# A change to a kernel

A Trainium2 kernel in raw Bass. Each change is traced through the code before it is run; then its result is given, and at the end why.

## The inputs

From the reference program:

~~~python
D_MODEL = 1024
BATCH = 1
SEQ = 256
DEPTH = 1
EPS = 1e-6
NEG = -1e30
A_HEADS = 8
A_KV_HEADS = 2
A_HEAD_DIM = 64
WINDOW = 128
BLOCK = 128
N_BUCKETS = 32
MAX_DISTANCE = 128
B_HEADS = 8
Q_LORA = 384
KV_LORA = 256
NOPE_DIM = 64
ROPE_DIM = 32
V_DIM = 64
ROPE_THETA = 10000.0
A_WIDTH = A_HEADS * A_HEAD_DIM
B_WIDTH = B_HEADS * V_DIM
MIX_WIDTH = A_WIDTH + B_WIDTH
IN_SPLITS = (A_WIDTH, A_KV_HEADS * A_HEAD_DIM, A_KV_HEADS * A_HEAD_DIM, Q_LORA, KV_LORA, ROPE_DIM)
IN_WIDTH = sum(IN_SPLITS)
N_EXPERTS = 16
EXPERT_FF = 1024
CAPACITY_FACTOR = 2
DEPTH_2 = 2
N_MIXERS = 2
S5_GROUP = 16
S5_GROUPS = D_MODEL // S5_GROUP
S5_STATE = 64
S5_CHUNK = 128
DT_MIN = 1e-3
DT_MAX = 1e-1
FOX_HEADS = 16
FOX_HEAD_DIM = D_MODEL // FOX_HEADS
Q_BLOCK = 128
FGATE_B_LO = 2.0
FGATE_B_HI = 6.0
D_FF = 2816
CONV_W = 3
N_S5 = (DEPTH_2 + 1) // 2
N_FOX = DEPTH_2 // 2
_drawn_inputs = setup_inputs
def setup_inputs(seed=0):
    out = dict(first_inputs(seed))
    for name, value in second_inputs(seed + 1).items():
        if name != "x":
            out[name + "_2"] = value
    return out
def setup_inputs(seed=0):
    import zlib
    import numpy as np
    out = dict(_drawn_inputs(seed))
    spreads = {}
    factors = {'a_sink': 8.0,
     'norm_g_2': 8.0,
     'ada_b_2': 5.599,
     's5_lam_re_2': 64.0,
     's5_lam_im_2': 64.0,
     's5_log_dt_2': 64.0,
     's5_b_re_2': 64.0,
     's5_b_im_2': 64.0,
     's5_c_re_2': 64.0,
     's5_c_im_2': 64.0,
     'ffn_conv_b_2': 8.0,
     'final_g_2': 32.78}
    for name, (base, spread) in spreads.items():
        noise = np.random.default_rng([zlib.crc32(name.encode()), seed]).standard_normal(out[name].shape)
        drawn = base * np.exp(spread * noise) if base else spread * noise
        out[name] = __import__('jax').numpy.asarray(drawn.astype(out[name].dtype))
    for name, factor in factors.items():
        out[name] = (out[name] * factor).astype(out[name].dtype)
    return out
~~~

## The kernel

This version passes the check below. Parts that the changes do not touch are left out, as marked.

~~~python
from contextlib import ExitStack
import concourse.bass as bass
import numpy as np
from concourse import mybir
F32 = mybir.dt.float32
I32 = mybir.dt.int32
F32R = mybir.dt.float32r
ALU = mybir.AluOpType
ACT = mybir.ActivationFunctionType
AX = mybir.AxisListType
ds = bass.ds
P = 128
# ... lines 13 to 15 left out
NC = D // P
# ... lines 17 to 22 left out
BANK = 512
# ... lines 24 to 41 left out
DFF = 2816
NF = DFF // P
# ... lines 44 to 50 stand in the diff
    for name, n in [("ln1", 8), ("ln2", 8), ("cq", 3), ("ckv", 2), ("outg", 8), ("norm", 32), ("s5d", 8),
                    ("convw", 2 * 3 * NF), ("convb", 2 * NF), ("adab", LAYERS * 24), ("c", 8), ("lre", PAIRS),
# ... lines 53 to 58 left out
CONST = {"ident": (0, 128), "anti": (128, 128), "mask": (256, 256), "sel4": (512, 32), "sel1": (544, 1),
# ... lines 60 to 62 left out
def constants():
# ... lines 64 to 71 left out
    part("sel4")[p, p % 32] = 1
    part("sel1")[::32] = 1
# ... lines 74 to 95 left out
def weight_plan():
    order, slot_of, nth, before, high_slot = [], {}, {}, {}, {}
# ... lines 98 to 114 left out
    load("ada", 1)
    load("qkvb", 2)
    load("ada", ADA_FIRST - 2)
    load("w_o", 2, apart=True)
    load("ada", 1)
    load("expert", SLOTS, NE)
    load("s5", 2, apart=True)
    load("ada", 8, to=4)
    load("s5", 1, apart=True, to=0)
    load("ada", 2, to=2)
    load("s5", 1, apart=True, to=4)
    load("ada", 2, to=2)
# ... lines 127 to 134 left out
def released(name, i):
    if name == "w_in":
        return "z_mm", 2 * (i + 1)
    if name == "ada":
        return "ada_mm", i + 1
# ... lines 140 to 151 left out
ADA_FIRST = 12
SPLIT_TURNS = (1, 3, 4, 5, 6, 7)
ADA_AT = [((2 * c,), (2 * c + 1,)) for c in range(6)] + [((12,), ()), ((), ())]
def build(nc, x, cons, cols, rows, relb, wrt, wff, bf16z, w_in, w_qb, w_kvb, w_o, w_gate, w_up, w_down, ada_w,
          s5_in, s5_glu, s5_out, braw, craw, fox_in, fox_out, up0, dn0, up1, dn1, final_g, out):
    order, slot_of, nth_of, before, high_slot = weight_plan()
    line_dram = nc.dram_tensor("bias_line", [AH, BANK], F32).ap()
    with ExitStack() as ctx:
        def sb(name, shape, dt=F32):
            return ctx.enter_context(nc.sbuf_tensor(name, shape, dt))
        sems = {}
        def S(name):
            if name not in sems:
                sems[name] = ctx.enter_context(nc.semaphore(name))
            return sems[name]
        ps = ctx.enter_context(nc.psum_tensor("ps", [P, 8, BANK], F32))
        with nc.sbuf_tensor("ring", [P, SLOTS, SLOT], F32) as ring:
            pass
        ringr = sb("ring_parts", [P, SLOTS, SLOT], F32R)
        X = sb("X", [P, NT, D])
        with nc.sbuf_tensor("XH", [P, 2 * NT * D], F32) as XH:
            pass
        XHr = sb("XH_parts", [P, 2 * NT * D], F32R)
# ... lines 175 to 177 left out
        kc = sb("kc", [P, CONST["all"][1]])
        pc = sb("pc", [P, COLS["all"][1]])
        pr = sb("pr", [P, ROWS["all"][1]])
        rb = sb("rb", [BUCKETS + 1, AH])
        wr = sb("wr", [P, NC, NE])
        wf = sb("wf", [P, NC, FH])
        zb = sb("zb", [1, BANK], mybir.dt.bfloat16)
# ... lines 185 to 191 stand in the diff
        warm = sb("warm", [P, 1])
        adaS = sb("adaS", [P, 2, BANK])
# ... lines 194 to 196 left out
        SPLIT = sb("W_parts", [P, WN], F32R)
# ... lines 198 to 204 left out
        def K(name, rows_=P):
            a, n = CONST[name]
            return kc[0:rows_, a:a + n]
# ... lines 208 to 211 left out
        def CC(name):
            a, n = COLS[name]
            return pc[:, a:a + n]
# ... lines 215 to 217 left out
        ident = K("ident")
# ... lines 219 to 234 left out
        ss13 = sb("ss13", [P, NT, 13])
        rs13 = sb("rs13", [P, NT, 13])
        ss24 = sb("ss24", [P, NT, 24])
        rs24 = sb("rs24", [P, NT, 24])
        krot = sb("krot", [P, NT, ROPE])
        rt = PT_[:, 0:512].rearrange("p (k h d) -> p k h d", k=4, h=8)
        UNITS = 8
        mx = sb("mx", [P, UNITS, 8])
        ngm = sb("ngm", [P, UNITS, 8])
        den = sb("den", [P, UNITS, 8])
        rin = sb("rin", [P, UNITS, 8])
        snk = sb("snk", [P, 2, 8])
# ... lines 247 to 262 left out
        br_ = adaS[:, :, :].rearrange("p k (r c) -> p k r c", c=S5C)
# ... lines 264 to 275 left out
        lg = sb("lg", [P, NT, NE])
        aff = sb("aff", [P, NT, NE])
        posT = sb("posT", [P, NT, NE])
        rmx = sb("rmx", [P, 4, NT])
        m8 = sb("m8", [NE, 8])
        mag = sb("mag", [P, PAIRS])
        mag4 = sb("mag4", [P, PAIRS])
# ... lines 283 to 317 left out
        GB = adaS[:, :, :].rearrange("p b n -> p (b n)")
# ... lines 319 to 338 left out
        Fc = sb("Fc", [P, NT, FH])
# ... lines 340 to 342 left out
        def apart_high(act, n):
            name = APART[n]
            act.wait_ge(filled_sem[slot_of[name]], filled_at(*name))
            act.activation(ringr[:, high_slot[name], :], ring[:, slot_of[name], :], ACT.Copy
# ... lines 347 to 393 left out
        def _(sp):
# ... lines 395 to 426 left out
            for name, i in order:
# ... lines 428 to 431 left out
                elif name == "ada":
                    load(begin(name, i), SLOT, block(ada_w, i))
                elif name == "qkvb":
                    load(begin(name, i), (3 * 768, 2 * 1024)[i], (w_qb, w_kvb)[i])
                elif name == "w_o":
                    load(begin(name, i), SLOT, block(w_o, i))
                elif name == "expert" and i == 0:
# ... lines 439 to 441 left out
                elif name == "s5":
                    load(begin(name, i), SLOT, block((s5_in, s5_glu, s5_out)[i // 2], i % 2))
                elif name == "up0" and i == 0:
# ... lines 445 to 447 left out
                elif name == "fox":
                    load(begin(name, i), SLOT, block(fox_in, i) if i < 6 else block(fox_out, i - 6))
                elif name == "up1" and i == 0:
# ... lines 451 to 458 left out
        def _(pe):
            def filled(name, i, more=0):
                s = slot_of[name, i]
                pe.wait_ge(filled_sem[s], filled_at(name, i, more))
                return ring[:, s, :]
            def mm(o, l, r, a, z_, **kw):
                return pe.matmul(o, l, r, start=a, stop=z_, skip_group_check=True, **kw)
# ... lines 466 to 485 left out
            def first_ready(k):
                pe.wait_ge(S("ht_act"), k + 1)
# ... lines 488 to 512 stand in the diff
                else:
# ... lines 514 to 517 left out
            def rows_by_parts(name, i, lh, ll, banks, sem, turned=None):
                wh, wl = parts(name, i)
                for t in range(NT):
                    for c in range(NC):
                        if turned is not None and t == 0 and c == NC // 2:
                            second_ready(turned)
                        for j, (l, w) in enumerate(((lh, wh), (ll, wh), (lh, wl))):
                            last = mm(ps[:, banks[t], :], l[:, c, t * P:t * P + P], w[:, c, :], c + j == 0,
                                      c == NC - 1 and j == 2)
                    last.then_inc(S(sem), 1)
            def features(name, i, rh, rl, banks, sem, second_half=None, turned=None):
                wh, wl = parts(name, i)
                for f in range(4):
                    for c in range(NC):
# ... lines 532 to 535 left out
                        for j, (w, h) in enumerate(((wh, rh), (wl, rh), (wh, rl))):
                            last = mm(ps[:, banks[f // 2], (f % 2) * T:(f % 2) * T + T],
# ... lines 538 to 540 left out
            def gate_rows(layer, banks):
                for c in range(NC):
                    last = mm(ps[:, banks[c // 4], (c % 4) * P:(c % 4) * P + P],
                              mod[:, layer, 16 + c:17 + c].to_broadcast([P, P]), ident, True, True)
# ... lines 545 to 548 left out
            for n, (_, w) in enumerate(Z_COLS):
                wz = filled("w_in", n)[:, 0:NC * w].rearrange("p (c n) -> p c n", c=NC)
                for t in range(NT):
                    for c in range(NC):
                        last = mm(ps[:, 2 * n + t, 0:w], HT[:, c, t * P:t * P + P], wz[:, c, 0:w], c == 0, c == 7)
                    last.then_inc(S("z_mm"), 1)
                if n == 0:
# ... lines 556 to 562 stand in the diff
            for t in range(NT):
                for h in range(AH):
# ... lines 565 to 568 left out
            for t in range(NT):
                for g in range(AKV):
# ... lines 571 to 577 stand in the diff
                    pe.wait_ge(S("qa_copied"), 1)
                for t in range(NT):
                    o = (j % 2) * T + t * P
                    last = pe.transpose(ps[:, (5, 6, 0)[j // 2], o:o + P], z[:, t, Z_CQ + j * P:Z_CQ + j * P + P],
# ... lines 582 to 588 stand in the diff
            for t in range(NT):
                for n in range(2):
                    for c in range(3):
# ... lines 592 to 598 stand in the diff
                for n in range(2):
                    if t == 1 and n == 1:
                        pe.wait_ge(S("qkv_copied"), 1)
                    for c in range(2):
# ... lines 603 to 616 stand in the diff
                t = g // 2 % 2
                for h in range(4 * (g % 2), 4 * (g % 2) + 4):
# ... lines 619 to 621 left out
            def scores(s):
                u, t, half, n = half_unit(s)
                for h in range(4 * (s % 2), 4 * (s % 2) + 4):
                    o = score(h, n)
                    if u < 2:
                        mm(o, qTa[0:AD, h, t * P:t * P + P], kTa[0:AD, h // 4, :], True, False)
                        last = mm(o, K("anti"), Lb[:, h, P * (1 - t):P * (1 - t) + T], False, True)
                    elif u < 4:
                        last = mm(o, qTb[0:BQ, h, t * P:t * P + P], kTb[0:BQ, h, :], True, True)
                    else:
                        f, r = (8 * half + h) // 2, h % 2
                        last = mm(o, fqT[64 * r:64 * r + 64, f, t * P:t * P + P],
# ... lines 634 to 646 left out
            def outputs(g):
# ... lines 648 to 652 left out
                for hh in range(2):
                    h = 2 * (g % 4) + hh
                    for kb in range(n // P):
                        if u < 2:
                            v = z[:, kb, Z_V + AD * (h // 4):Z_V + AD * (h // 4) + AD]
                        elif u < 4:
# ... lines 659 to 663 left out
                        last = mm(ps[:, 6, 64 * h:64 * h + 64], pt[:, g % 2, o:o + P], v, kb == 0,
                                  kb == n // P - 1)
                last.then_inc(S("pv_mm"), 1)
            def attention(first, between):
                scores(first)
                scores(first + 1)
                for s in range(first, first + 8):
                    turn_probs(2 * s)
                    turn_probs(2 * s + 1)
                    if s < first + 6:
                        scores(s + 2)
# ... lines 675 to 704 stand in the diff
                    last = mm(ps[:, 4, t * NE:t * NE + NE], HT[:, c, t * P:t * P + P], wr[:, c, :], c == 0, c == 7)
            last.then_inc(S("logits_mm"), 1)
# ... lines 707 to 711 left out
            for t in range(NT):
                last = pe.transpose(ps[:, 6, t * NE:t * NE + NE], aft[0:NE, 5, t * P:t * P + P],
                                    K("ident")[0:NE, 0:NE])
# ... lines 715 to 717 left out
            for c in range(NC):
                if c == 7:
                    pe.wait_ge(S("xe_copied"), 1)
                for t in range(NT):
                    for part in (xgh, xgl):
                        last = mm(ps[:, c % 7, :], part[:, t * D + c * P:t * D + c * P + P], GallR[:, t, :],
# ... lines 724 to 730 stand in the diff
                def grouped(j, lhs, bank, first):
                    w = filled("expert", j, i * 2 + b).rearrange("p (c n) -> p c n", c=4)
                    for n in range(2):
                        for c in range(4):
                            last = mm(ps[32 * c:32 * c + 32, bank + n, :], lhs[:, c, :],
                                      w[:, c, BANK * n:BANK * n + BANK], first, not first,
                                      tile_position=(0, 32 * c))
# ... lines 738 to 746 left out
                for s_, (src, sem) in enumerate(((Gs, "g_copied"), (Us, "u_copied"))):
                    pe.wait_ge(S(sem), at(1, 1))
                    for f in range(NC):
                        last = mm(ps[:, 4, s_ * T + f * CAP:s_ * T + f * CAP + CAP], src[:, f * P:f * P + P],
                                  K("sel4"), True, True)
# ... lines 752 to 756 left out
                if b:
                    pe.wait_ge(S("table_ready"), i + 1)
                    for k in range(2):
                        for n in range(SL):
                            o = (k * SL + n) * S5P
                            last = mm(ps[:, 7, o:o + S5P], Bx[:, k, n, :], K("sel64"), True, True)
                    for q in range(4):
                        for k in range(2):
                            last = mm(ps[32 * q:32 * q + 32, 4, 0:SL * S5C], Bx[:, k, 0, 32 * q:32 * q + 32],
                                      OW[:, q, k, 0:SL, :].rearrange("p n c -> p (n c)"), k == 0, k == 1,
                                      tile_position=(0, 32 * q))
# ... lines 768 to 770 left out
                for n in range(2):
                    for t in range(NT):
                        mm(ps[:, 2 * n + t, :], ScT[:, t * P:t * P + P], Ys[:, BANK * n:BANK * n + BANK],
# ... lines 774 to 785 left out
            def bu(ct):
# ... lines 787 to 789 left out
                for k in range(2):
                    for n in range(SL):
                        for q in range(4):
                            r = slice(32 * q, 32 * q + 32)
                            last = mm(ps[:, q, k * TJ:k * TJ + TJ], Bst[r, ct % 2, k, n, :],
                                      uP[r, ct, SL - 1 - n, :], n == 0, n == SL - 1, tile_position=(32 * q, 0))
                last.then_inc(S("bu_mm"), 1)
            def near(ct):
                pe.wait_ge(S("near_ready"), 2 * ct + 2)
                if ct >= 2:
                    pe.wait_ge(S("y_copied"), ct - 1)
                for n in range(SL):
                    w = (SL - n) * TJ
                    mm(ps[:, 4 + ct % 2, n * TJ:T], Kx[:, ct % 2, n, :], uT[:, ct, 0:w], n == 0, False)
            def far(ct):
                pe.wait_ge(S("st_ready"), 2 * ct + 2)
                pe.wait_ge(S("rot_out"), ct + 1)
                for n in range(SL):
                    for k in range(2):
                        for q in range(4):
                            last = mm(ps[32 * q:32 * q + 32, 4 + ct % 2, n * TJ:n * TJ + TJ],
                                      Cst[:, ct % 2, q, k * SL + n, :], xst[:, ct % 2, q, k, 0:TJ], False, k == 1,
# ... lines 812 to 821 stand in the diff
                for k in ADA_AT[ct][0]:
                    ada_step(k)
                if ct + 1 < NC:
                    bu(ct + 1)
                for k in ADA_AT[ct][1]:
# ... lines 827 to 833 stand in the diff
            for i in range(2):
                features("s5", 2 + i, XNr, yl, (2 * i, 2 * i + 1), "glu_mm", None if i else "y_low")
# ... lines 836 to 839 left out
            def ffn(k, turned):
                turn(turned)
                for b in range(4, 8):
                    mm(ps[:, b, :], zb[0:1, 0:P], zb[0:1, :], True, False)
                def up(i, b, first=False):
                    pe.wait_ge(S("up_low"), i * 2 + (NF * k + b + 1))
                    for a in range(2):
                        for c in range(NC):
                            if first and a == 0 and c == NC // 2:
                                second_ready(turned)
                            for j, (w, h) in enumerate(((uh, HTh), (ul, HTh), (uh, HTl))):
                                last = mm(ps[:, b, a * T:a * T + T], w[:, b, a, c * P:c * P + P], h[:, c, :],
                                          c + j == 0, c == NC - 1 and j == 2)
                    last.then_inc(S("up_mm"), 1)
                def down(i, b, closing=False):
                    pe.wait_ge(S("down_low"), i * 2 + (NF * k + b + 1))
                    pe.wait_ge(S("g_ready"), i * 2 + (NF * k + b + 1))
                    for n in range(2):
                        for t in range(NT):
                            for g, w in ((gh, dh), (gl, dh), (gh, dl)):
                                last = mm(ps[:, 4 + 2 * n + t, :], g[:, b, t * P:t * P + P],
# ... lines 861 to 866 left out
                def closed(b):
                    mm(ps[:, b, :], zb[0:1, 0:P], zb[0:1, :], False, True).then_inc(S("ffn_mm"), 1)
# ... lines 869 to 887 left out
            for c in range(NC):
                last = mm(ps[0:FH, 4, 0:T], wf[:, c, :], HT[:, c, :], c == 0, c == NC - 1)
# ... lines 890 to 895 left out
            for t in range(NT):
                last = pe.transpose(ps[:, 5, t * FH:t * FH + FH], ft[0:FH, 0, t * P:t * P + P],
                                    K("ident")[0:FH, 0:FH])
            last.then_inc(S("F_turned"), 1)
            for j in range(FH // 2):
                if j >= 2:
                    pe.wait_ge(S("nf_ready"), j - 1)
                for h in range(2):
                    last = mm(ps[:, 6 + j % 2, h * T:h * T + T],
                              K("ident")[0:FH, 2 * j + h:2 * j + h + 1].to_broadcast([FH, P]), ft[0:FH, 1, :],
# ... lines 906 to 918 left out
        def _(act):
# ... lines 920 to 928 left out
            def root(k, before, value, scaled=True):
# ... lines 930 to 935 left out
                if scaled:
                    act.wait_ge(S("rs_ready"), k + 1)
                    for half, done in ((0, "xn_first1"), (1, "xn_normed1")):
                        a = slice(half * BANK, half * BANK + BANK)
                        act.activation(XN[:, 1, a], X[:, 1, a], ACT.Copy, scale=rs[:, 1:2]).then_inc(S(done), 1)
            def features_in(k, scale, bias, split=None):
                for c in range(4):
                    act.wait_ge(S("xn_turned"), 4 * k + c // 2 + 1)
                    last = act.activation(HT[:, c, :], ps[:, c // 2, (c % 2) * T:(c % 2) * T + T],
                                          ACT.Identity if bias else ACT.Copy,
                                          **({"bias": bias(c)} if bias else {}), scale=scale(c) if scale else 1.0)
                if split:
                    own(last)
                    act.wait_ge(S("xn_turned"), 4 * k + 4)
                    last = act.activation(split[0][:, 0:4, :], HT[:, 0:4, :], ACT.Copy)
                last.then_inc(S("ht_act"), 1)
# ... lines 952 to 965 stand in the diff
                scale = float(BQ) ** -0.5 if 2 <= u < 4 else 1.0
                if s >= 2:
# ... lines 968 to 973 left out
                    act.activation(snk[:, u, :], snk[:, u, :], ACT.Exp).then_inc(S("sink_exp"), 1)
            act.wait_ge(S("ident_loaded"), 16)
# ... lines 976 to 982 stand in the diff
                    act.activation(rs13[:, :, 0:10], ss13[:, :, 0:10], ACT.Sqrt).then_inc(S("z_std"), 1)
                for t in range(NT):
                    act.wait_ge(S("z_mm"), 2 * n + t + 1)
                    act.activation(z[:, t, a:a + w], ps[:, 2 * n + t, 0:w], ACT.Copy).then_inc(S("z_copied"), 1)
                if n == 0:
                    act.wait_ge(S("line_mm"), 1)
                    act.activation(lineS[:, 0:LINE], ps[0:AH, 6, 0:LINE], ACT.Copy).then_inc(S("line_copied"), 1)
# ... lines 990 to 992 left out
            act.dma_start(Lb[:, :, :], bass.AP(line_dram.tensor, 0, [[1, P], [BANK, AH], [1, 384]])
# ... lines 994 to 1012 stand in the diff
                    act.activation(rs24[:, :, 0:16], ss24[:, :, 0:16], ACT.Sqrt).then_inc(S("qkv_std"), 1)
                act.wait_ge(S("qkv_mm"), g + 1)
                t, n = g // 2 % 2, g % 2
                if g < 4:
                    act.activation(qb[:, t, 384 * n:384 * n + 384], ps[:, g, 0:384],
                                   ACT.Copy).then_inc(S("qkv_copied"), 1)
# ... lines 1019 to 1026 stand in the diff
                act.wait_ge(S("qb_turned"), g + 1)
                t, h = g // 2, 4 * (g % 2)
# ... lines 1029 to 1062 stand in the diff
            act.activation(xgh, XNf, ACT.Copy).then_inc(S("rows_high"), 1)
            act.wait_ge(S("logit_max"), 1)
# ... lines 1065 to 1068 left out
            for c in range(NC):
                act.wait_ge(S("xe_mm"), c + 1)
                act.activation(xeA[:, c, :], ps[:, c % 7, :], ACT.Copy, scale=C("ln2", c)
                               ).then_inc(S("xe_copied"), 1)
            def expert(i, b):
# ... lines 1074 to 1076 left out
                act.activation(Gs.rearrange("p (b n) -> p b n", b=2), ps[:, 0:2, :],
                               ACT.Copy).then_inc(S("g_copied"), 1)
                act.wait_ge(S("sct_mm"), at(1, 1))
                act.activation(ScT[:, :], ps[:, 7, 0:T], ACT.Copy).then_inc(S("sct_copied"), 1)
                act.wait_ge(S("sum_mm"), at(1, 1))
                act.activation(sT[:, :], ps[:, 4, 0:T], ACT.Silu).then_inc(S("silu_done"), 1)
                act.wait_ge(S("expert_mm"), at(6, 6))
                act.activation(Ys[:, 0:BANK], ps[:, 5, :], ACT.Copy).then_inc(S("y0_copied"), 1)
                if b:
                    act.wait_ge(S("table_mm"), i + 1)
                    act.activation(Bt_[:, ds(i * BANK, BANK)], ps[:, 7, :], ACT.Copy
# ... lines 1088 to 1091 left out
            def cst(ct):
                if ct >= 2:
                    act.wait_ge(S("cy_mm"), ct - 1)
                for g in range(2):
                    h = slice(64 * g, 64 * g + 64)
                    last = act.activation(Cst[h, ct % 2, :, :, 16 * g:16 * g + 16].rearrange("p q m c -> p (q m) c"),
                                          O[h, 4 * ct:4 * ct + 4, :, :, :].rearrange("p q k n c -> p (q k n) c"),
                                          ACT.Copy)
                last.then_inc(S("st_ready"), 1)
            def bst(ct):
                if ct >= 2:
                    act.wait_ge(S("bu_mm"), ct - 1)
                for g in range(2):
                    last = act.activation(Bst[:, ct % 2, :, :, 64 * g:64 * g + 64].rearrange("p k n s -> p (k n) s"),
                                          Bt[:, ct, :, :], ACT.Copy, scale=K("mask2")[:, g:g + 1])
# ... lines 1107 to 1116 left out
            for j in range(4):
                act.wait_ge(S("u_mm"), j + 1)
                for c in range(2):
                    last = act.activation(uP[:, 2 * j + c, :, :],
# ... lines 1121 to 1130 stand in the diff
                if ct + 2 < NC:
                    bst(ct + 2)
# ... lines 1133 to 1135 left out
                act.activation(HT[:, ct, :].rearrange("p (j i) -> p i j", i=SL),
                               ps[:, 4 + ct % 2, 0:T].rearrange("p (i j) -> p i j", i=SL), ACT.Gelu_apprx_tanh
                               ).then_inc(S("y_copied"), 1)
                if ct + 2 < NC:
                    cst(ct + 2)
                if ct == 4:
                    act.activation(XNr[:, 0:4, :], HT[:, 0:4, :], ACT.Copy).then_inc(S("y_high"), 1)
                if ct in (4, 6):
                    apart_high(act, 2 + (ct - 4) // 2)
            act.wait_ge(S("y_copied"), NC)
            act.activation(XNr[:, 4:8, :], HT[:, 4:8, :], ACT.Copy).then_inc(S("y_high"), 1)
            apart_high(act, 4)
            act.wait_ge(S("gate_mm"), 1)
            act.activation(GBs.rearrange("p (b n) -> p b n", b=2), ps[:, 6:8, :], ACT.Copy
# ... lines 1150 to 1156 left out
            def ffn(k, turned, layer, roots):
                def up_high(i, b, first=False):
# ... lines 1159 to 1162 left out
                    act.activation(uh[:, b], ring[:, slot_of[name, b], 0:2048].rearrange("p (a n) -> p a n", a=2),
                                   ACT.Copy).then_inc(S("up_high"), 1)
                def down_high(i, b, first=False):
# ... lines 1166 to 1169 left out
                    act.activation(dh[:, b, :], ring[:, slot_of[name, b], 0:D], ACT.Copy
# ... lines 1171 to 1173 left out
                features_in(turned, lambda c: gsc[:, layer, c:c + 1], lambda c: mod[:, layer, c:c + 1],
# ... lines 1175 to 1177 left out
                act.wait_ge(S("gate_mm"), layer + 1)
                act.activation(GB.rearrange("p (b n) -> p b n", b=2), ps[:, 2:4, :], ACT.Copy
                               ).then_inc(S("gate_copied"), 1)
                def tiles(i, ups, first=False):
                    for b in range(2):
                        act.wait_ge(S("up_mm"), i * 2 + (NF * k + b + 1))
                        act.activation(apd[:, b, 2:2 + T], ps[:, b, 0:T], ACT.Copy).then_inc(S("a_copied"), 1)
                        act.wait_ge(S("conv_done"), i * 2 + (NF * k + b + 1))
                        act.activation(sl[:, b, :], cv[:, b, :], ACT.Silu).then_inc(S("conv_silu"), 1)
# ... lines 1187 to 1190 left out
                        elif ups:
# ... lines 1192 to 1201 left out
            for j in range(4):
                act.wait_ge(S("fox_mm"), j + 1)
                act.activation(fqT[:, 2 * j:2 * j + 2, :], ps[:, j, :].rearrange("p (c t) -> p c t", c=2),
                               ACT.Copy, scale=float(FD) ** -0.5).then_inc(S("fq_copied"), 1)
# ... lines 1206 to 1212 left out
            for j in range(4):
                act.wait_ge(S("fox_mm"), 9 + j)
                n, t = j // 2, j % 2
                act.activation(fv[:, t, BANK * n:BANK * n + BANK], ps[:, j, :], ACT.Copy
# ... lines 1217 to 1222 left out
            act.activation(GBx.rearrange("p (b n) -> p b n", b=2), ps[:, 0:2, :], ACT.Copy
# ... lines 1224 to 1228 left out
            root(6, "x_gated", 4, False)
        @block.gpsimd
# ... lines 1231 to 1236 stand in the diff
                own(pool.tensor_copy(ringr[:, high, :], ring[:, raw, :]))
                tt(ringr[:, raw, :], ring[:, raw, :], ringr[:, high, :].bitcast(F32), ALU.subtract
# ... lines 1239 to 1251 left out
            def doubled(m):
                bc, bs = (pairs(tk[:, k, :]).to_broadcast([P, NC, 4, m]) for k in (10, 11))
# ... lines 1254 to 1294 left out
            def table(ct):
                r = slice(4 * ct, 4 * ct + 4)
                def power(x, n):
                    return x[:, 0:n, r].unsqueeze(3).to_broadcast([P, n, 4, S5C])
                def raw(k):
                    return br_[:, k, r, :].unsqueeze(1).to_broadcast([P, SL, 4, S5C])
                def out(k):
                    return Ck[:, r, k, :].unsqueeze(1).to_broadcast([P, 5, 4, S5C])
# ... lines 1303 to 1309 left out
                for g in range(2):
                    pool.tensor_scalar(Bx_.rearrange("p (m g c) -> p m g c", g=2, c=S5C)[:, :, g, :],
                                       Bc_.rearrange("p (m c) -> p m c", c=S5C), K("half2")[:, g:g + 1], None,
# ... lines 1313 to 1339 left out
            def decay(ct):
                if ct >= 2:
                    pool.wait_ge(S("rot_out"), ct - 1)
                pool.tensor_copy(dt_[:, ct % 2, :].rearrange("p (q j) -> p q j", q=4)[:, :, 1:TJ],
                                 mag4[:, 4 * ct:4 * ct + 4].unsqueeze(2).to_broadcast([P, 4, TJ - 1])
                                 ).then_inc(S("near_ready"), 1)
            def kx(ct):
                if ct >= 2:
                    pool.wait_ge(S("cy_mm"), ct - 1)
                tt(Kx[:, ct % 2].rearrange("p n (g c) -> p n g c", g=8),
                   Kc[:, ct].unsqueeze(2).to_broadcast([P, SL, 8, S5C]),
                   K("mask8").unsqueeze(1).unsqueeze(3).to_broadcast([P, SL, 8, S5C]), ALU.mult
# ... lines 1352 to 1368 left out
        def _(v):
# ... lines 1370 to 1384 left out
            def features_in(k, scale, bias, split=None):
                for c in range(4, 8):
# ... lines 1387 to 1390 left out
                    elif bias is None:
# ... lines 1392 to 1533 left out
            def probs_copied(g):
# ... lines 1535 to 1539 left out
                if n == P:
                    dst, src = (x.rearrange("p (h k) -> p h k", h=2)[:, :, 0:P]
                                for x in (pt[:, g % 2, :], ps[:, 4 + g % 2, :]))
                else:
                    dst, src = pt[:, g % 2, :], ps[:, 4 + g % 2, :]
                v.tensor_copy(dst, src).then_inc(S("pt_copied"), 1)
# ... lines 1546 to 1586 left out
            def exponential(dst, src):
# ... lines 1588 to 1598 left out
                own(stt(dst, p, 1.0, bits, ALU.add, ALU.mult))
            exponential(tk[:, 0, :], CC("ldt"))
            own(tt(tk[:, 1, :], CC("lre"), tk[:, 0, :], ALU.mult))
            exponential(mag[:, :], tk[:, 1, :])
            own(tt(tk[:, 2, :], CC("lim"), tk[:, 0, :], ALU.mult))
# ... lines 1604 to 1617 left out
            lre, lim = CC("lre"), CC("lim")
# ... lines 1619 to 1671 left out
            for t in range(NT):
                last = tt(GallR[:, t, :].rearrange("p (e s) -> p e s", s=CAP),
# ... lines 1674 to 1687 stand in the diff
                for t in range(NT):
                    last = ts(Gw[:, t, :], K("slot"), posT[:, t, ds(i * 2 + b, 1)], aff[:, t, ds(i * 2 + b, 1)],
# ... lines 1690 to 1697 left out
                if b:
                    v.wait_ge(S("table_mm"), i + 1)
                    kc = Kc_[:, ds(i * (SL * S5C), SL * S5C)]
                    stt(kc[:, 0:S5C], K("mask16"), pc[:, ds(i + COLS["s5d"][0], 1)], ps[:, 4, 0:S5C], ALU.mult,
# ... lines 1702 to 1728 left out
            def turns(ct):
                return (E[:, ct, s:s + 1, :, :].to_broadcast([P, 2, 4, TJ]) for s in range(2))
# ... lines 1731 to 1747 left out
            for ct in range(NC):
# ... lines 1749 to 1767 left out
                    v.wait_ge(S("cy_mm"), ct - 1)
                tt(xst[:, b, :, 0, 1:TJ + 1], to[:, 0, 0], to[:, 1, 1], ALU.subtract)
# ... lines 1770 to 1776 stand in the diff
            for j in range(4):
                if j == 2:
# ... lines 1779 to 1787 left out
            def ffn(k, turned, layer, roots):
# ... lines 1789 to 1799 left out
                features_in(turned, lambda c: gsc[:, layer, c:c + 1], lambda c: mod[:, layer, c:c + 1],
# ... lines 1801 to 1805 left out
                def tiles(i, ups):
                    for b in range(2):
# ... lines 1808 to 1824 left out
                        elif ups:
# ... lines 1826 to 1831 left out
                v.wait_ge(S("gate_copied"), layer + 1)
# ... lines 1833 to 1858 left out
            for j in range(FH // 2):
                v.wait_ge(S("nf_mm"), j + 1)
                src = ps[:, 6 + j % 2, :].rearrange("p (h k) -> p h k", h=2)
                tt(nf[:, 2 * j:2 * j + 2, 0:T], src, K("mask").unsqueeze(1).to_broadcast([P, 2, T]), ALU.add)
                tt(nf[:, 2 * j:2 * j + 2, T:T + P], src[:, :, 0:P],
                   K("mask")[:, P:T].unsqueeze(1).to_broadcast([P, 2, P]), ALU.add).then_inc(S("nf_ready"), 1)
# ... lines 1865 to 1937 left out
~~~

## The check

Each version is built for the chip and then run in the instruction-level simulator with its race detector on. The run must end, and the outputs must be finite and agree with the reference within bounds. A version can fail by a data race, a semaphore race, a deadlock, NaN or inf, wrong values, a read of memory that it has not written, or a refusal by the build. The simulator fills memory that was never written with NaN and refuses most reads of bytes that still belong to an earlier tile.

## Change 1, to the kernel above

~~~diff
--- before.py
+++ after.py
@@ -44,7 +44,8 @@
 LAYERS = 4
 SLOTS = 6
 SLOT = 4096
-ADA_STEPS = LAYERS * 6
+STEPS = 6
+ADA_STEPS = LAYERS * STEPS
 COLS = {}
 def _layout():
     at = 0
@@ -185,7 +186,7 @@
         modraw = sb("modraw", [P, LAYERS, 24])
         mod = sb("mod", [P, LAYERS, 24])
         gsc = sb("gsc", [P, LAYERS, NC])
-        silc = sb("silc", [P, NC])
+        silz = sb("silz", [P, NC, STEPS + 31])
         ss = sb("ss", [P, NT])
         std = sb("std", [P, NT])
         rs = sb("rs", [P, NT])
@@ -488,25 +489,25 @@
                 pe.wait_ge(S("ht_low0"), SPLIT_TURNS.index(k) + 1)
             def second_ready(k):
                 pe.wait_ge(S("ht_dve"), k + 1)
-            def ada_product(n, w):
-                w = w.rearrange("p (c n) -> p c n", c=NC)
+            def ada_product(n):
+                m = n % STEPS
+                w = filled("ada", n).rearrange("p (c n) -> p c n", c=NC)
+                if n == 0:
+                    pe.wait_ge(S("silu_c"), 1)
+                elif m == 0:
+                    pe.wait_ge(S("ada_copied"), n // STEPS)
+                    pe.wait_ge(S("ada_kept"), n // STEPS)
                 for c in range(NC):
                     j = c % 4
-                    last = mm(ps[32 * j:32 * j + 32, 7, :], silc[:, c:c + 1].to_broadcast([P, 32]), w[:, c, :],
-                              c < 4, c >= 4, tile_position=(0, 32 * j))
+                    last = mm(ps[32 * j:32 * j + 32, 7, :], silz[:, c, STEPS - 1 - m:STEPS + 31 - m], w[:, c, :],
+                              m == 0 and c < 4, m == STEPS - 1 and c >= 4, tile_position=(0, 32 * j))
                 last.then_inc(S("ada_mm"), 1)
-            def ada_turn(n, b, bank):
-                pe.wait_ge(S("ada_copied"), n + 1)
+            def ada_turn(layer):
+                pe.wait_ge(S("ada_copied"), layer + 1)
                 for k in range(4):
-                    last = mm(ps[:, bank, k:k + 1], adaS[:, b, k * P:k * P + P], K("sel1"), True, True)
+                    last = mm(ps[:, 7, STEPS * k:STEPS * k + STEPS], adaS[:, layer % 2, k * P:k * P + P],
+                              K("sel4")[:, 0:STEPS], True, True)
                 last.then_inc(S("ada_turned"), 1)
-            def ada_first(n):
-                w = filled("ada", n)
-                if n == 0:
-                    pe.wait_ge(S("silu_c"), 1)
-                else:
-                    pe.wait_ge(S("ada_kept"), n)
-                ada_product(n, w)
             def parts(name, i):
                 if name == "w_o":
                     pe.wait_ge(S("wo_low"), i + 1)
@@ -556,7 +557,7 @@
                     pe.wait_ge(S("params"), 16 * N_PARAMS)
                     mm(ps[0:AH, 6, 0:LINE], rb[:, :], K("onehot", BUCKETS + 1), True, True
                        ).then_inc(S("line_mm"), 1)
-            ada_first(0)
+            ada_product(0)
             pe.wait_ge(S("z_copied"), 6)
             pe.wait_ge(S("line_copied"), 1)
             pe.wait_ge(S("za_normed"), 1)
@@ -571,7 +572,6 @@
                     last = pe.transpose(ps[0:AD, 4, (2 * t + g) * P:(2 * t + g) * P + P],
                                         z[:, t, Z_K + g * AD:Z_K + g * AD + AD], ident)
             last.then_inc(S("ka_turned"), 1)
-            ada_turn(0, 0, 7)
             pe.wait_ge(S("zc_normed"), 1)
             for j in range(5):
                 if j == 4:
@@ -582,7 +582,7 @@
                                         ident)
                 if j in (1, 3, 4):
                     last.then_inc(S("c_turned"), 1)
-            ada_first(1)
+            ada_product(1)
             pe.wait_ge(S("c_copied"), 5)
             pe.wait_ge(S("qa_copied"), 4)
             wq = filled("qkvb", 0)[:, 0:3 * 768].rearrange("p (c n) -> p c n", c=3)
@@ -592,7 +592,6 @@
                         last = mm(ps[:, 2 * t + n, 0:384], cT[:, c, t * P:t * P + P],
                                   wq[:, c, 384 * n:384 * n + 384], c == 0, c == 2)
                     last.then_inc(S("qkv_mm"), 1)
-            ada_turn(1, 1, 7)
             wk = filled("qkvb", 1)[:, 0:2 * 1024].rearrange("p (c n) -> p c n", c=2)
             pe.wait_ge(S("ka_copied"), 1)
             for t in range(NT):
@@ -603,14 +602,13 @@
                         last = mm(ps[:, (4, 5, 6, 0)[2 * t + n], :], cT[:, 3 + c, t * P:t * P + P],
                                   wk[:, c, BANK * n:BANK * n + BANK], c == 0, c == 1)
                     last.then_inc(S("qkv_mm"), 1)
-            ada_first(2)
+            ada_product(2)
             pe.wait_ge(S("qkv_copied"), 8)
             for g in range(8):
                 if g == 0:
                     pe.wait_ge(S("qb_rotated"), 2)
                 if g == 4:
-                    ada_turn(2, 0, 7)
-                    ada_first(3)
+                    ada_product(3)
                     pe.wait_ge(S("kb_normed"), 1)
                 if g == 7:
                     pe.wait_ge(S("qb_copied"), 1)
@@ -675,30 +673,25 @@
                     between(s)
                     outputs(2 * s)
                     outputs(2 * s + 1)
-            ada_turn(3, 1, 7)
             pe.wait_ge(S("qb_copied"), 4)
             pe.wait_ge(S("kb_copied"), 4)
             pe.wait_ge(S("line_spread"), 16)
             def ada_between(s):
-                n = 4 + s // 2
-                if s % 2 == 0:
-                    ada_first(n)
-                else:
-                    ada_turn(n, n % 2, 7)
+                if s in (0, 2, 6):
+                    ada_product(4 + s // 2 - s // 6)
+                if s == 4:
+                    ada_turn(0)
             attention(0, ada_between)
-            for n in (8, 9):
-                ada_first(n)
-                ada_turn(n, n % 2, 7)
+            for n in (7, 8, 9):
+                ada_product(n)
             turn(1)
-            ada_first(10)
+            ada_product(10)
             first_ready(1)
             for i in range(2):
                 rows_by_parts("w_o", i, XNr, wol, ((4, 5), (6, 0))[i], "wo_mm", turned=None if i else 1)
-                if i == 0:
-                    ada_turn(10, 0, 7)
-            ada_first(11)
-            ada_turn(11, 1, 7)
+            ada_product(11)
             turn(2)
+            ada_turn(1)
             ht_ready(2)
             for t in range(NT):
                 for c in range(NC):
@@ -724,7 +717,7 @@
                                   t == 0 and part is xgh, t == 1 and part is xgl)
                 last.then_inc(S("xe_mm"), 1)
             pe.wait_ge(S("xe_copied"), 8)
-            pe.wait_ge(S("ada_kept"), ADA_FIRST)
+            pe.wait_ge(S("ada_kept"), ADA_FIRST // STEPS)
             def expert(i, b):
                 def at(per, add):
                     return i * (2 * per) + (b * per + add)
@@ -812,10 +805,10 @@
                                       tile_position=(0, 32 * q))
                 last.then_inc(S("cy_mm"), 1)
             def ada_step(k):
-                if k:
-                    ada_turn(ADA_FIRST + k - 1, (k - 1) % 2, 6)
+                if k and k % STEPS == 0:
+                    ada_turn((ADA_FIRST + k) // STEPS - 1)
                 if k < ADA_STEPS - ADA_FIRST:
-                    ada_product(ADA_FIRST + k, filled("ada", ADA_FIRST + k))
+                    ada_product(ADA_FIRST + k)
             bu(0)
             for ct in range(NC):
                 near(ct)
@@ -827,7 +820,7 @@
                     ada_step(k)
                 if ct == NC - 1:
                     pe.wait_ge(S("mod_ready"), 1)
-                    pe.wait_ge(S("ada_kept"), ADA_STEPS)
+                    pe.wait_ge(S("ada_kept"), LAYERS)
                     gate_rows(0, (6, 7))
                 far(ct)
             pe.wait_ge(S("y_low"), 1)
@@ -952,14 +945,14 @@
                 if split:
                     act.wait_ge(S("ht_wide"), SPLIT_TURNS.index(k) + 1)
                     act.activation(split[0][:, 4:8, :], HT[:, 4:8, :], ACT.Copy).then_inc(S("ht_high"), 1)
-            def ada_copy(n, b):
-                act.wait_ge(S("ada_mm"), n + 1)
-                act.activation(adaS[:, b, :], ps[:, 7, :], ACT.Copy).then_inc(S("ada_copied"), 1)
-            def ada_keep(n, dst, bank):
-                act.wait_ge(S("ada_turned"), n + 1)
-                act.activation(dst, ps[:, bank, 0:4], ACT.Copy).then_inc(S("ada_kept"), 1)
-            def ada_keep_first(n):
-                ada_keep(n, modraw[:, n // 6, 4 * (n % 6):4 * (n % 6) + 4], 7)
+            def ada_copy(layer):
+                act.wait_ge(S("ada_mm"), STEPS * (layer + 1))
+                act.activation(adaS[:, layer % 2, :], ps[:, 7, :], ACT.Copy).then_inc(S("ada_copied"), 1)
+            def ada_keep(layer):
+                act.wait_ge(S("ada_turned"), layer + 1)
+                act.activation(modraw[:, layer, :].rearrange("p (m k) -> p k m", k=4),
+                               ps[:, 7, 0:4 * STEPS].rearrange("p (k m) -> p k m", k=4), ACT.Copy
+                               ).then_inc(S("ada_kept"), 1)
             def exponentials(s):
                 u, t, half, n = half_unit(s)
                 act.wait_ge(S("max_ready"), s + 1)
@@ -976,7 +969,8 @@
             root(0, "x1_loaded", 16)
             act.wait_ge(S("cols_loaded"), 16)
             features_in(0, lambda c: C("ln1", c), None)
-            act.activation(silc[:, :], CC("c"), ACT.Silu).then_inc(S("silu_c"), 1)
+            act.wait_ge(S("silz_zero"), 1)
+            act.activation(silz[:, :, STEPS - 1], CC("c"), ACT.Silu).then_inc(S("silu_c"), 1)
             for n, (a, w) in enumerate(Z_COLS):
                 if n == 2:
                     act.wait_ge(S("z_var"), 1)
@@ -994,19 +988,16 @@
                           ).then_inc(S("line_spread"), 16)
             act.wait_ge(S("z_var"), 2)
             act.activation(rs13[:, :, 10:13], ss13[:, :, 10:13], ACT.Sqrt).then_inc(S("z_std"), 1)
-            ada_copy(0, 0)
             for g in range(4):
                 act.wait_ge(S("qa_turned"), g + 1)
                 t, h = g // 2, 4 * (g % 2)
                 act.activation(qTa[0:AD, h:h + 4, t * P:t * P + P],
                                ps[0:AD, g, :].rearrange("p (h t) -> p h t", h=4), ACT.Copy,
                                scale=C("aq")[0:AD]).then_inc(S("qa_copied"), 1)
-            ada_keep_first(0)
             for j in range(5):
                 act.wait_ge(S("c_turned"), j // 2 + 1)
                 act.activation(cT[:, j, :], ps[:, (5, 6, 0)[j // 2], (j % 2) * T:(j % 2) * T + T], ACT.Copy,
                                scale=C("cq", j) if j < 3 else C("ckv", j - 3)).then_inc(S("c_copied"), 1)
-            ada_copy(1, 1)
             for g in range(8):
                 if g == 6:
                     act.wait_ge(S("qkv_var"), 1)
@@ -1019,8 +1010,6 @@
                 else:
                     act.activation(kv[:, t, BANK * n:BANK * n + BANK], ps[:, (4, 5, 6, 0)[g - 4], :],
                                    ACT.Copy).then_inc(S("qkv_copied"), 1)
-            ada_keep_first(1)
-            ada_copy(2, 0)
             act.wait_ge(S("qkv_var"), 2)
             act.activation(rs24[:, :, 16:24], ss24[:, :, 16:24], ACT.Sqrt).then_inc(S("qkv_std"), 1)
             for g in range(4):
@@ -1029,34 +1018,24 @@
                 act.activation(qTb[0:BQ, h:h + 4, t * P:t * P + P],
                                ps[0:BQ, g, :].rearrange("p (h t) -> p h t", h=4), ACT.Copy,
                                scale=C("qbg")[0:BQ]).then_inc(S("qb_copied"), 1)
-            ada_keep_first(2)
-            ada_copy(3, 1)
-            ada_keep_first(3)
             act.wait_ge(S("qkv_mm"), 8)
             for s in range(8):
                 exponentials(s)
-                if s % 2:
-                    ada_copy(4 + s // 2, s // 2 % 2)
-                elif s:
-                    ada_keep_first(3 + s // 2)
-            ada_keep_first(7)
-            ada_copy(8, 0)
-            ada_keep_first(8)
+                if s == 3:
+                    ada_copy(0)
+                if s == 5:
+                    ada_keep(0)
             act.wait_ge(S("qkv_var"), 3)
             act.dma_start(craw_[:, :], craw).then_inc(S("c_loaded"), 16)
             act.activation(rs13[:, 0, 0:4], ss13[:, 0, 0:4], ACT.Sqrt).then_inc(S("qkv_std"), 1)
-            ada_copy(9, 1)
-            ada_keep_first(9)
             features_in(1, lambda c: C("outg", c), None, (XNr, wol))
-            ada_copy(10, 0)
             act.wait_ge(S("s5_mul"), 1)
             act.activation(tk[:, 5, :], tk[:, 3, :], ACT.Sin).then_inc(S("s5a"), 1)
             act.activation(tk[:, 6, :], tk[:, 4, :], ACT.Sin).then_inc(S("s5a"), 1)
-            ada_keep_first(10)
-            ada_copy(11, 1)
+            ada_copy(1)
             root(1, "x_added", 4)
-            ada_keep_first(11)
-            act.wait_ge(S("ada_kept"), ADA_FIRST)
+            ada_keep(1)
+            act.wait_ge(S("ada_kept"), ADA_FIRST // STEPS)
             act.dma_start(adaS[:, :, :].rearrange("p k n -> p (k n)"), braw).then_inc(S("b_loaded"), 16)
             features_in(2, lambda c: C("ln2", c), None)
             act.wait_ge(S("xn_turned"), 12)
@@ -1121,10 +1100,10 @@
                                           ps[:, 4 + j, c * T:c * T + T].rearrange("p (j i) -> p i j", i=SL), ACT.Copy)
                 last.then_inc(S("u_copied5"), 1)
             def ada_step(k):
-                if k:
-                    ada_keep(ADA_FIRST + k - 1, modraw[:, 2 + (k - 1) // 6, 4 * ((k - 1) % 6):4 * ((k - 1) % 6) + 4], 6)
-                if k < ADA_STEPS - ADA_FIRST:
-                    ada_copy(ADA_FIRST + k, k % 2)
+                if k and k % STEPS == 0:
+                    ada_keep((ADA_FIRST + k) // STEPS - 1)
+                if k % STEPS == STEPS - 1:
+                    ada_copy((ADA_FIRST + k) // STEPS)
             for ct in range(NC):
                 for k in ADA_AT[ct][0]:
                     ada_step(k)
@@ -1231,6 +1210,7 @@
         def _(pool):
             own = Chain(pool, "pool_own")
             tt = pool.tensor_tensor
+            pool.memset(silz[:, :, :], 0.0).then_inc(S("silz_zero"), 1)
             for i in range(2):
                 raw, high = slot_of["w_o", i], high_slot["w_o", i]
                 pool.wait_ge(filled_sem[raw], filled_at("w_o", i))
@@ -1674,14 +1654,14 @@
                           K("slot")[:, 0:CAP].unsqueeze(1).to_broadcast([P, NE, CAP]),
                           bcast(posT[:, t, :], [P, NE, CAP]), ALU.is_equal)
             last.then_inc(S("gall_ready"), 1)
-            def modulation(steps, a, b):
-                v.wait_ge(S("ada_kept"), steps)
+            def modulation(kept, a, b):
+                v.wait_ge(S("ada_kept"), kept)
                 own(tt(mod[:, a:b, :], modraw[:, a:b, :],
                        CC("adab").rearrange("p (l n) -> p l n", l=LAYERS)[:, a:b], ALU.add))
                 own(ts(gsc[:, a:b, :], mod[:, a:b, 8:16], 1.0, None, ALU.add))
                 tt(gsc[:, a:b, :], gsc[:, a:b, :], CC("norm").rearrange("p (l n) -> p l n", l=LAYERS)[:, a:b],
                    ALU.mult).then_inc(S("mod_ready"), 1)
-            modulation(ADA_FIRST, 0, 1)
+            modulation(ADA_FIRST // STEPS, 0, 1)
             def expert(i, b):
                 def at(per, add):
                     return i * (2 * per) + (b * per + add)
@@ -1770,7 +1750,7 @@
                 tt(xst[:, b, :, 1, 1:TJ + 1], to[:, 0, 1], to[:, 1, 0], ALU.add).then_inc(S("rot_out"), 1)
                 if ct == 5:
                     y_low(0)
-            modulation(ADA_STEPS, 1, LAYERS)
+            modulation(LAYERS, 1, LAYERS)
             y_low(1)
             v.wait_ge(S("w_low0"), 4)
             apart_low(v, 4, 0)
~~~

### Trace

1. Diff, in order.
 - Constants: `STEPS = 6`, `ADA_STEPS = 24` still.
 - `silc [P,8]` becomes `silz [P,8,37]`, F32.
 - PE: `ada_product(n)` accumulates six steps of a layer in bank 7. `ada_turn(layer)` turns all six into bank 7, columns 0 to 23. `ada_first` is gone.
 - PE call sites: products 0 to 3 stay put and their turns go. Attention holds products 4, 5, 6 and turn 0; then come 7 to 11 and turn 1.
 - The expert and gate waits on `ada_kept` become 2 and 4. PE `ada_step` turns at k = 6 and 12 only, in bank 7 instead of 6.
 - ACT: `ada_copy` and `ada_keep` run per layer, many calls are removed, and a `silz_zero` wait is added.
 - Pool: memset of `silz`. DVE: `modulation` counts 2 and 4.

2. Operand of the product. `silz[:, c, STEPS - 1 - m:STEPS + 31 - m]` is 5:37 for m=0, 2:34 for m=3 and 0:32 for m=5, all inside 37 and 32 wide. The only nonzero column, index 5, lands at row m of the block. Chunk c adds into quadrant j = c%4. Rows 6 to 31 receive zeros, which the memset makes real. All F32, with SBUF operands and a PSUM output.

3. Who writes `silz` first? Pool's `memset` increments `silz_zero`; ACT waits 1, writes `silz[:, :, STEPS - 1]` ([P,8], stride 37) and increments `silu_c`. PE waits `silu_c` at n == 0, before any read. The memset is Pool's first instruction and waits on nothing, so no cycle. Growth is 1184 - 32 = 1152 bytes per partition; the full total cannot be formed from the printed lines.

4. Accumulation flags. `m == 0 and c < 4` starts each of the four quadrants once per layer, c = 0..3. On trn2 the Trainium skill's PSUM page says that `first_mm` clears the whole 2 KiB bank on the quadrants written, so a foreign start in bank 7 within a layer would destroy sums. Does one occur?
 - Layer 0: z uses banks 0 to 5, the line 6, the qa turns 0 to 3, ka 4, c 5, 6, 0, qkv 0 to 3 and then 4, 5, 6, 0. The kb turn banks are left out, but the old code kept product 3 in bank 7 while g = 4..7 ran, and the g == 7 wait on `qb_copied` fits bank 0.
 - Attention: probabilities use 4 and 5, outputs 6. The score banks are left out; the old even/odd product and turn lived in bank 7 across `scores(s + 2)`.
 - Layer 1: turn(1) is read from banks 0 to 3 (`c // 2`), w_o uses 4, 5, 6, 0.
 - Layers 2 and 3: `bu` uses 0 to 3, near and far 4 and 5; the gate uses 6 and 7 only at ct == 7.
 No foreign start shows.

5. The turn. `sel4[p, p % 32] = 1`, so column m sums rows m, 32+m, 64+m and 96+m of `adaS`: the four partial sums of step m. The result sits at 6k+m. `ada_keep` reads "(k m) -> p k m" and writes modraw at 4m+k, where the old code put `4 * (n % 6)` plus k. The values agree. Four starts in one bank clear bits but not data, and nothing accumulates on them.

6. Bank 7 reuse. Copy 0 waits `ada_mm` 6. Turn 0 waits `ada_copied` 1, keep 0 waits `ada_turned` 1, and product 6 waits `ada_copied` 1 and `ada_kept` 1. Product 12 waits 2 and 2, product 18 waits 3 and 3. The experts' bank 7 use follows `ada_kept` 2, and `gate_rows(0, (6, 7))` follows `ada_kept` 4. No read overlaps a write. Each of these counters has one incrementing engine in queue order, so no threshold can be met by a different increment.

7. Deadlock in attention? `4 + s // 2 - s // 6` gives 4, 5, 6 for s = 0, 2, 6. ACT stops after exponentials(3) for `ada_mm` 6; PE reaches product 5 at between(2), needing exponentials(2) for its probabilities, already done. ACT then does 4 and 5 and waits for turn 0 at between(4), which needs exponentials(4), done. Product 6 at between(6) needs keep 0, which ACT finishes before exponentials(6). No cycle. Product order is unchanged, so `released` ("ada_mm", i + 1) still matches the load order.

8. Around turn 1: ACT does copy(1) (`ada_mm` 12), root(1), keep(1). PE does product 11, turn(2), `ada_turn(1)`. turn(2) needs root(1)'s output, which precedes keep(1). It closes.

9. S5. ACT copies at k=5 (17//6=2) and k=11 (23//6=3), and keeps at k=6 (layer 2) and k=12 (layer 3). PE at k=6 turns layer 2, then product 18 waits keep(2), which ACT reaches at the head of ct=3. PE's near(3) needs only `y_copied` 2. PE's product 17 comes before far(2), so copy(2) is not behind `cy_mm` 3. The position of ACT's second step is left out. The last trip, k=12, lies at ct=6, before the gate at ct=7.

10. `adaS` reuse. The braw DMA follows ACT's wait on `ada_kept` 2, hence both turns' reads. Layers 2 and 3 write halves 0 and 1 at `ada_mm` 18 and 24, later than the old 13 and 14, so Pool's reads of `br_` have at least the old protection.

11. Waits lost with removed blocks on PE.
 - `ada_kept` 1 to 3 implied ACT copies that PE also awaits by name: `qa_copied` 4, `c_copied` 5, `qkv_copied` 8, `qb_copied` 4.
 - Between the w_o halves, turn 10 implied ACT had left bank 0; `first_ready(1)` waits `ht_act` 2, after ACT's reads of banks 0 and 1.

12. Waits lost on ACT. exponentials(0) formerly followed turn 3; `max_ready` 1 now supplies that, since scores(0) come after the same turns on PE, whose matmuls complete in order. The `craw_` DMA formerly followed `ada_turned` 9, after attention. Could it now overwrite something attention still reads? It follows exponentials(7) and `qkv_var` 3, the output statistics that feed turn(1). What `craw_` overlays and DVE's third increment are left out, so the printed lines show no conflict.

13. Weighing. `modulation` waits 2 and 4, matching two and four keeps. No certain fault was found. The riskiest new access is the long-lived sum in bank 7 with its turn into the same bank, closed by `pe.wait_ge(S("ada_copied"), layer + 1)` and the m == 0 waits. Residual risk lies in the `craw_` overlay and space. The forecast is a pass.

Verdict before the run: it passes the check (chance of passing: 85 in 100).

### Result

The version failed with a data race.

~~~text
RaceCondition: Single-core race (core 0)
READ(XH) without proper synchronization with prior op WRITE(XH) which is Activation instruction #242, but this READ is only synchronized with Activation instructions through #241.
Prior Instruction I-4325 : ACT Activation wait:S[cy_mm]>=4 out=[dt.float32@XH_set+2816:[[4096, 128], [1, 4], [4, 64]]] in=[dt.float32@ps_set+2560:[[4096, 128], [1, 256]], 0, 1, 0] func=ActivationFunctionType.Gelu_apprx_tanh  update:S[y_copied]++1
Current Instruction I-4337 : ACT Activation out=[dt.float32r@XH_parts_set:[[4096, 128], [1, 1024]]] in=[dt.float32@XH_set+2048:[[4096, 128], [1, 1024]], 0, 1, 0] func=ActivationFunctionType.Copy  update:S[y_high]++1
~~~

## Trying a fix

The prior write, Activation #242, waits `cy_mm` 4 and writes XH at 2816: the Gelu of `HT[:, 3, :]`. The read at 2048, 1024 wide, is the first `y_high` copy of `HT[:, 0:4, :]`, at ct == 4; only #241 is known done. Nothing in that branch waits for `y_copied`. Formerly ACT's step 8 at ct=4 copied after that Gelu; PE's step 9 turned behind `ada_copied` 21 and then ran `far(4)`, so `cy_mm` 5 carried the Gelu's completion back. Now `if k % STEPS == STEPS - 1:` and the matching turn test empty steps 8 and 9, while `near(4)` awaits only `y_copied` 3. The repair must order the copy after four Gelus. A wait at the reader does so without restoring ada traffic; the later `y_high` copy already awaits NC.

~~~diff
--- before.py
+++ after.py
@@ -1119,4 +1119,5 @@
                     cst(ct + 2)
                 if ct == 4:
+                    act.wait_ge(S("y_copied"), ct + 1)
                     act.activation(XNr[:, 0:4, :], HT[:, 0:4, :], ACT.Copy).then_inc(S("y_high"), 1)
                 if ct in (4, 6):
~~~

At ct == 4 exactly five Gelus stand earlier in ACT's queue, so `y_copied` 5 is reached without any later instruction, covers `HT[:, 0:4, :]` and leaves no uncounted increment in flight. No space or count changes and no deadlock arises. Bank 7 and `adaS` reuse stay ordered by `ada_mm`, `ada_copied` and `ada_kept`. The remaining risk is another accidental ordering lost with the removed ada steps, in left-out S5 lines, that this race hid. Chance of passing: 86 in 100.

The patched version passed the check.

The run confirms that `y_copied` 5 closes the race and that no further fault shows; the patched version was not run on a chip. It cures the fault with one count more than needed: the read ends before `HT[:, 4, :]`, so 4 would do. The word "empty" in the try holds for ACT's steps 8 and 9 only: PE's step 9 loses its turn, with the wait on `ada_copied`, but still issues product 21. All of the change stays, and the printed lines show no second place to mend.

## Why change 1 failed

Issue order on ACT is not enough: by the race message, a reader must be synchronized with the completion of an earlier write on its own engine. Before the change the copy in ACT's step 8 and the turn in PE's step 9 supplied that by a round trip through PE.

Chip harm is unclear: the Trainium skill's VectorE page measured stale same-engine reads between consecutive instructions, one intervening DVE op removing them; here several ACT instructions intervene, and ScalarE at that distance is not settled.

The trace in hindsight. Step 12, "Waits lost on ACT", stops at the `craw_` DMA. Step 9 runs `ada_step` in S5 but follows only the steps that still act; it never asks what the ones emptied on ACT, k = 0 to 4 and 7 to 10, used to order. Neither step asks whether a read on ACT of ACT's own earlier write still has a wait that covers it.

The printed code gave a sign: the sibling copy of `HT[:, 4:8, :]` has `act.wait_ge(S("y_copied"), NC)`, while the copy of `HT[:, 0:4, :]` has no such wait, so it leaned on something else.

Step 11 reviews lost waits only for PE before S5. Step 13 is wrong in its forecast of a pass and in its choice of the riskiest access: the fault lay in an old access whose ordering the change removed. Its residual risks, `craw_` and space, did not materialise in the run; the patched version keeps the same `craw_` DMA.

To carry over. When a change removes a round trip of semaphores through another engine, list each later access that the trip may have ordered, an engine's reads of its own earlier writes included, and check that a remaining wait or chain of waits covers the access it depends on. A sibling read that has its own explicit wait may point to one that borrowed its order.
